# A change to a kernel

A Trainium2 kernel in Tile. Each change is traced through the code before it is run; then its result is given, and at the end why.

## The inputs

From the reference program:

~~~python
D_MODEL = 2048
BATCH = 1
SEQ = 512
DEPTH = 1
CONV_WIDTH = 3
CONV_GROUPS = 8
D_CONV = D_MODEL // 2
HGRN_HEADS = 8
HGRN_DK = 128
HGRN_DV = (D_MODEL // 2) // HGRN_HEADS
D_HGRN_K = HGRN_HEADS * HGRN_DK
D_HGRN_V = HGRN_HEADS * HGRN_DV
CHUNK = 64
D_FF = ((8 * D_MODEL // 3 + 255) // 256) * 256
N_MOD = 6
EPS = 1e-6
SPLITS = (D_CONV, D_CONV, D_CONV, D_HGRN_K, D_HGRN_K, D_HGRN_V, D_HGRN_V, D_MODEL, D_MODEL)
D_IN = sum(SPLITS)
kernel_name = "hybrid_conv_hgrn2_gated_merge_block"
_drawn_inputs = setup_inputs
def setup_inputs(seed: int = 0) -> dict:
    key = jax.random.key(seed)
    ks = jax.random.split(key, 20)
    def nrm(k, shape, fan_in):
        return jax.random.normal(k, shape, jnp.float32) * (fan_in ** -0.5)
    def gain(k, shape):
        return 1.0 + 0.02 * jax.random.normal(k, shape, jnp.float32)
    return {
        "x": jax.random.normal(ks[0], (BATCH, SEQ, D_MODEL), jnp.float32),
        "c": jax.random.normal(ks[1], (BATCH, D_MODEL), jnp.float32),
        "w_ada": nrm(ks[2], (DEPTH, D_MODEL, N_MOD * D_MODEL), D_MODEL) * 0.5,
        "b_ada": 0.02 * jax.random.normal(ks[3], (DEPTH, N_MOD * D_MODEL), jnp.float32),
        "norm_mix_g": gain(ks[4], (DEPTH, D_MODEL)),
        "w_in": nrm(ks[5], (DEPTH, D_MODEL, D_IN), D_MODEL),
        "conv_w": nrm(ks[6], (DEPTH, CONV_WIDTH, D_CONV), CONV_WIDTH),
        "lb_param": jax.random.normal(ks[7], (DEPTH + 1, D_HGRN_K), jnp.float32),
        "gnorm_g": gain(ks[8], (DEPTH, HGRN_DV)),
        "w_conv_out": nrm(ks[9], (DEPTH, D_CONV, D_MODEL), D_CONV),
        "w_hgrn_out": nrm(ks[10], (DEPTH, D_HGRN_V, D_MODEL), D_HGRN_V),
        "w_o": nrm(ks[11], (DEPTH, D_MODEL, D_MODEL), D_MODEL),
        "norm_ffn_g": gain(ks[12], (DEPTH, D_MODEL)),
        "w_ffn_gate": nrm(ks[13], (DEPTH, D_MODEL, D_FF), D_MODEL),
        "w_ffn_up": nrm(ks[14], (DEPTH, D_MODEL, D_FF), D_MODEL),
        "w_ffn_down": nrm(ks[15], (DEPTH, D_FF, D_MODEL), D_FF),
        "norm_final_g": gain(ks[16], (D_MODEL,)),
    }
def setup_inputs(seed=0):
    import zlib
    import numpy as np
    out = dict(_drawn_inputs(seed))
    spreads = {}
    factors = {'norm_mix_g': 7.437,
     'lb_param': 21.726,
     'gnorm_g': 200.0,
     'norm_ffn_g': 64.0,
     'norm_final_g': 24.111}
    for name, (base, spread) in spreads.items():
        noise = np.random.default_rng([zlib.crc32(name.encode()), seed]).standard_normal(out[name].shape)
        drawn = base * np.exp(spread * noise) if base else spread * noise
        out[name] = __import__('jax').numpy.asarray(drawn.astype(out[name].dtype))
    for name, factor in factors.items():
        out[name] = (out[name] * factor).astype(out[name].dtype)
    return out
~~~

## The kernel

This version passes the check below. Parts that the changes do not touch are left out, as marked.

~~~python
from contextlib import ExitStack
import concourse.bass as bass
import concourse.tile as tile
from concourse import mybir
from concourse._compat import with_exitstack
F32 = mybir.dt.float32
F32R = mybir.dt.float32r
U32 = mybir.dt.uint32
AF = mybir.ActivationFunctionType
ALU = mybir.AluOpType
P = 128
T = 512
D = 2048
KC = 16
EPS = 1e-6
LEVELS = (32, 16, 8, 4, 2, 1)
NLV = len(LEVELS) + 1
LOOK = 2
ULOOK = 2
DVE_BUDGET = 2.4
MODS_COST = 1.33
NS = 7
EARLY = 3
TD = 3
RAMP = 6
HCB = 5
COL_C = 0
COL_B = 16
COL_GM = 112
COL_GF = 128
COL_GL = 144
COL_GN = 160
COL_LB = 161
COL_CW = 177
NCOL = 201
GUARD_T = 2.0 ** -32
GUARD_A = 2.0 ** 64 - 2.0 ** 40
GUARD_C = -64.0 * 0.6931471805599453 / GUARD_A
@with_exitstack
def hybrid_block_kernel(ctx: ExitStack, tc: tile.TileContext, xt, cols, wam, war, wst, win, wco, who, wo, wg, wu, wd,
                        cf, out):
    nc = tc.nc
    cnt = [0]
    def nm(s):
        cnt[0] += 1
        return f"{s}{cnt[0]}"
    pp = ctx.enter_context(tc.tile_pool(name="persist", bufs=1, reuse_waits="tile"))
    xpool = ctx.enter_context(tc.tile_pool(name="xact", bufs=8, reuse_waits="tile"))
    s1 = ctx.enter_context(ExitStack())
    r1 = ctx.enter_context(ExitStack())
    cp = r1.enter_context(tc.tile_pool(name="const", bufs=1, side="right", reuse_waits="tile"))
    wmp = r1.enter_context(tc.tile_pool(name="wmod", bufs=2, side="right", reuse_waits="tile"))
    wp = s1.enter_context(tc.tile_pool(name="wts", bufs=3, reuse_waits="tile"))
    bpool = s1.enter_context(tc.tile_pool(name="actb", bufs=5, reuse_waits="tile"))
    opool = r1.enter_context(tc.tile_pool(name="acto", bufs=8, side="right", reuse_waits="tile"))
    hpool = s1.enter_context(tc.tile_pool(name="acth", bufs=16, reuse_waits="tile"))
    pools = {"x": xpool, "b": bpool, "o": opool, "h": hpool}
    def psum_pools(stack, *kinds):
        return [stack.enter_context(tc.tile_pool(name=f"{k}ps{nm('')}", bufs=n, space=bass.MemoryType.PSUM, reuse_waits="tile"))
                for k, n in kinds]
    ps1 = ctx.enter_context(ExitStack())
    psp = {}
    psp["mm"], psp["aux"] = psum_pools(ps1, ("mm", 3), ("aux", 2))
    def act(dt=F32, shape=(P, 2, T), g="b"):
        return pools[g].tile(list(shape), dt, tag="act" + g, name=nm(g))
    def aux(shape=(P, T)):
        return psp["aux"].tile(list(shape), F32, tag="aux", name=nm("x"))
    def mmt(shape=(P, 2, T)):
        return psp["mm"].tile(list(shape), F32, tag="mm", name=nm("m"))
    V, S, G, TE = nc.vector, nc.scalar, nc.gpsimd, nc.tensor
    cfs = cp.tile([P, 640 + 64 * NLV], F32, name="cfs")
    ones = pp.tile([P, P], F32, name="ones")
    col = pp.tile([P, NCOL], F32, name="col")
    nc.sync.dma_start(col, cols)
    nc.sync.dma_start(ones, cf[:, 0:128])
    nc.sync.dma_start(cfs, cf[:, 128:768 + 64 * NLV])
    ident = cfs[:, 0:128]
    rmask = cfs[:, 128:640]
    cms = cfs[:, 640:640 + 64 * NLV].bitcast(U32).rearrange("p (l j) -> p l j", j=64)
    csil = cp.tile([P, KC], F32, name="csil")
    modc = pp.tile([P, 96], F32, name="modc")
    lbc = cp.tile([P, 64], F32, name="lbc")
    smat = cp.tile([P, 2, 4, P], F32, name="smat")
    epsc = pp.tile([P, 1], F32, name="epsc")
    rt = pp.tile([P, T], F32, name="rt")
    accs = pp.tile([P, T], F32, name="accs")
    rowt = rt
    G.memset(epsc, EPS)
    def flat(t):
        return t.rearrange("p a b -> p (a b)")
    wlist = []
    wstate = {"dma": 0, "prep": 0, "use": 0, "raw": {}, "hl": {}}
    def w_dma():
        i = wstate["dma"]
        if i >= len(wlist):
            return
        raw = wp.tile([P, 1024], F32, tag="raw", name=nm("wr"))
        nw = wlist[i].shape[-1]
        nc.sync.dma_start(raw[:, 0:nw], wlist[i])
        wstate["raw"][i] = raw
        wstate["dma"] = i + 1
    def w_prep():
        i = wstate["prep"]
        if i >= len(wlist):
            return
        while wstate["dma"] <= i:
            w_dma()
        raw = wstate["raw"].pop(i)
        hi = wp.tile([P, 4, 256], F32R, tag="hi", name=nm("wh"))
        lo = wp.tile([P, 4, 256], F32R, tag="lo", name=nm("wl"))
        nw = wlist[i].shape[-1]
        S.copy(flat(hi)[:, 0:nw], raw[:, 0:nw])
        V.tensor_tensor(flat(lo)[:, 0:nw], raw[:, 0:nw], flat(hi)[:, 0:nw].bitcast(F32), op=ALU.subtract)
        wstate["hl"][i] = (hi, lo)
        wstate["prep"] = i + 1
    def next_w(look=LOOK):
        i = wstate["use"]
        while wstate["prep"] <= min(i + look, len(wlist) - 1):
            w_prep()
        while wstate["dma"] <= min(i + look + 1, len(wlist) - 1):
            w_dma()
        wstate["use"] = i + 1
        return wstate["hl"].pop(i)
    background = []
    slow = {"gen": None, "rate": 0.0, "credit": 0.0}
    def slow_step(used=0.0, k=None):
        slow["credit"] = min(max(slow["credit"] + slow["rate"] - used, -6.0), 6.0)
        while slow["gen"] is not None and (slow["credit"] >= MODS_COST or k == "all"):
            slow["credit"] -= MODS_COST
            try:
                next(slow["gen"])
            except StopIteration:
                slow["gen"] = None
    def bg(n=1):
        used = 0.0
        for _ in range(n):
            while background:
                try:
                    used += next(background[0]) or 0.0
                    break
                except StopIteration:
                    background.pop(0)
        slow_step(used)
    def drain():
        while background:
            bg()
    def split(src, g="b"):
        hi, lo = act(F32R, g=g), act(F32R, g=g)
        S.copy(flat(hi), flat(src))
        V.tensor_tensor(flat(lo), flat(src), flat(hi).bitcast(F32), op=ALU.subtract)
        return hi, lo
    def kslice(pairs, kc):
        hi, lo = pairs[kc // 2]
        return hi[:, kc % 2, :], lo[:, kc % 2, :]
    ALL = slice(0, T)
    HALF = (slice(0, T // 2), slice(T // 2, T))
    def mm3(ps, w, kc, n, a, first, last, tok=ALL):
        hi, lo = w
        ah, al = a[0][:, tok], a[1][:, tok]
        wh = hi[:, kc, n * P:(n + 1) * P]
        wl = lo[:, kc, n * P:(n + 1) * P]
        TE.matmul(ps, wh, ah, start=first, stop=False)
        TE.matmul(ps, wh, al, start=False, stop=False)
        TE.matmul(ps, wl, ah, start=False, stop=last)
    def proj(pairs, nkq, k0=0, nbg=1):
        ps = mmt()
        for kq in range(nkq):
            w = next_w()
            for kc in range(4):
                a = kslice(pairs, k0 + kq * 4 + kc)
                for n in range(2):
                    mm3(ps[:, n, :], w, kc, n, a, kq == 0 and kc == 0, kq == nkq - 1 and kc == 3)
            bg(nbg)
        return ps
    def proj_tok(pairs, tok, hook):
        ps = mmt()
        for kq in range(4):
            w = next_w()
            for kc in range(4):
                a = kslice(pairs, kq * 4 + kc)
                for n in range(2):
                    mm3(ps[:, n, tok], w, kc, n, a, kq == 0 and kc == 0, kq == 3 and kc == 3, tok)
            hook()
        return ps
    def rstd(ps, n, t, tok=ALL):
        S.activation(t[:, tok], ps, AF.Sqrt, bias=epsc, scale=1.0 / n)
        V.reciprocal(t[:, tok], t[:, tok])
        return t
    def bc2(a):
        return a.unsqueeze(1).to_broadcast([P, 2, T])
    def winblk(j):
        return [win[j, kq] for kq in range(4)]
    panels = [[24], [20, 4, 8], [24, 20, 4, 8], [24, 20, 4, 8], [24, 20, 4, 8]]
    for n in range(KC):
        g = n // 4
        wlist.append(wst[n][:, 0:512 if g else 768])
        if g and n % 4 < len(panels[g]):
            wlist.append(win[panels[g][n % 4], g - 1])
    wlist.extend(win[b, 3] for b in panels[4])
    wlist.extend(winblk(0))
    for hp in range(4):
        if hp:
            wlist.extend(winblk(12 + hp) + winblk(16 + hp) + winblk(24 + hp) + winblk(20 + hp))
        if hp < 3:
            wlist.extend(winblk(5 + hp) + winblk(9 + hp) + winblk(1 + hp))
    for j in range(8):
        wlist.extend(winblk(36 + j))
    for j in range(8):
        wlist.extend([who[j, kq] for kq in range(2)])
    for j in range(8):
        wlist.extend(winblk(28 + j) + [wco[j, kq] for kq in range(2)])
    for j in (0, 1, 2, 3, 4, 5, 6, 7, 6, 7):
        wlist.extend([wo[j, kq] for kq in range(4)])
    S.activation(csil, col[:, COL_C:COL_C + KC], AF.Silu)
    c32 = act()
# ... lines 216 to 219 left out
    for j in range(8):
# ... lines 221 to 223 left out
        S.activation(flat(sq), flat(xp), AF.Square)
        if accx is None:
            accx = sq
        else:
            V.tensor_tensor(flat(accx), flat(accx), flat(sq), op=ALU.add)
        xn.append(xp)
    ms = aux()
    for n in range(2):
        TE.matmul(ms, ones, accx[:, n, :], start=(n == 0), stop=(n == 1))
    rs = rstd(ms, D, rt)
    def mods_mm(n):
        aps = aux()
        for kq in range(4):
            wt = act(g="o")
            nc.sync.dma_start(flat(wt), wam[n, kq])
            wv = flat(wt).rearrange("p (k n) -> p k n", k=4)
            for k in range(4):
                TE.matmul(aps[32 * k:32 * k + 32, 0:256], c32v[:, kq * 4 + k, :], wv[:, k, :],
                          start=(kq == 0), stop=(kq == 3), skip_group_check=True)
        arow = smat[:, n % 2, 0:2, :].rearrange("p a b -> p (a b)")
        S.copy(arow, aps[:, 0:256])
        return arow
    def mods_h(n, arow):
        tps = aux()
        for i in range(2):
            TE.transpose(tps[:, i * P:(i + 1) * P], arow[:, i * P:(i + 1) * P], ident)
        scol = cp.tile([P, 6], F32, name=nm("scol"), tag="scol", bufs=3)
        V.tensor_reduce(scol[:, 0:2], tps[:, 0:256].rearrange("p (i q r) -> p i q r", q=4, r=32)[:, :, :, 0],
# ... lines 252 to 256 left out
        if e == 0:
            V.tensor_tensor(xn[j], xn[j], bc2(rs), op=ALU.mult)
            h.append((act(F32R, g="h"), act(F32R, g="h")))
        hh, hl = h[j]
        V.tensor_scalar(xn[j][:, e, :], xn[j][:, e, :], scol[:, 3:4], scol[:, 4:5], op0=ALU.mult, op1=ALU.add)
# ... lines 262 to 265 left out
    def v_block(ps, w, kq, first, last):
        hi, lo = w
        for kc in range(4):
            ah, al = kslice(h, kq * 4 + kc)
            f, l = first and kc == 0, last and kc == 3
            for t in range(4):
                ts_ = slice(t * P, (t + 1) * P)
                TE.matmul(ps[:, t, :], ah[:, ts_], hi[:, kc, :], start=f and t % 2 == 0, stop=False, skip_group_check=True)
                TE.matmul(ps[:, t, :], al[:, ts_], hi[:, kc, :], start=False, stop=False, skip_group_check=True)
                TE.matmul(ps[:, t, :], ah[:, ts_], lo[:, kc, :], start=False, stop=l, skip_group_check=True)
    def part_add(b, ps):
        if b not in part:
            part[b] = act(F32, (P, 4, 256) if b == 20 else (P, 2, T))
            S.copy(flat(part[b]), flat(ps))
        else:
            V.tensor_tensor(flat(part[b]), flat(part[b]), flat(ps), op=ALU.add)
    def panel(b, kq):
        w = next_w(1)
        if b == 20:
            ps = mmt((P, 4, 256))
            v_block(ps, w, kq, True, True)
        else:
            ps = mmt()
            for kc in range(4):
                a = kslice(h, kq * 4 + kc)
                for m in range(2):
                    mm3(ps[:, m, :], w, kc, m, a, kc == 0, kc == 3)
        part_add(b, ps)
# ... lines 294 to 322 left out
    def vproj():
        ps = mmt((P, 4, 256))
        for kq in range(4):
            v_block(ps, next_w(), kq, kq == 0, kq == 3)
            bg()
        return ps
    def evac_qfg(hp, pq, pf, pg):
        E = act(g="x")
        S.activation(flat(E), flat(pf), AF.Exp, scale=-1.0)
        q = act(g="x")
        S.activation(flat(q), flat(pq), AF.Silu)
        sg = act(g="x")
        S.activation(flat(sg), flat(pg), AF.Silu)
        return q, E, sg
    def evac_v(ps):
        v = act(F32, (P, 4, 256), g="x")
        S.copy(flat(v), flat(ps))
        return v
    o_t = []
    def late(a, lv):
        if lv == NLV - 1:
            return a
        m = LEVELS[lv]
        if len(a.shape) == 2:
            return a.rearrange("p (b j) -> p b j", j=2 * m)[:, :, m:2 * m]
        return a.rearrange("p c (b j) -> p c b j", j=2 * m)[:, :, :, m:2 * m]
    def core(hp, q, E, sg, v):
# ... lines 350 to 367 left out
        L = act(g="x")
# ... lines 369 to 371 left out
        for li in range(0, NLV, 2):
            xs = []
            for lv in range(li, min(li + 2, NLV)):
# ... lines 375 to 379 left out
                X = act()
# ... lines 381 to 389 left out
                V.tensor_tensor(Xv[:, :, m:2 * m], Xv[:, :, m:2 * m], qv[:, :, m:2 * m], op=ALU.mult)
                xs.append((X, X))
                yield 2.4
            for e in range(2):
                sp = aux((P, 2, 4, 64))
                for i, (xa, xb) in enumerate(xs):
                    for c in range(8):
                        pr = 64 * (c % 2)
                        tt = slice(c * 64, c * 64 + 64)
                        TE.matmul(late(sp[pr:pr + 64, i, c // 2, :], li + i), xa[:, e, tt], late(xb[:, e, tt], li + i),
                                  start=True, stop=True, skip_group_check=True)
                for i in range(len(xs)):
                    for pr in (0, 64):
                        mk = late(cms[pr:pr + 64, li + i, :], li + i)
# ... lines 404 to 407 left out
        EA = act(g="x")
        S.activation(flat(EA), flat(L), AF.Exp)
        EB = act(g="x")
# ... lines 411 to 414 left out
        gl = cp.tile([P, 24], F32, name=nm("gl"), tag="gl", bufs=2)
# ... lines 416 to 423 left out
        for e in range(2):
            sp = aux((P, 4, 64))
            for c in range(4):
                TE.matmul(sp[0:64, c, :], EB[:, e, c * 128:c * 128 + 64], EA[:, e, c * 128 + 64:c * 128 + 128],
                          start=True, stop=True, skip_group_check=True)
            S.copy(smat[0:64, e, :, 64:128], sp[0:64, :, :])
        yield 0.3
# ... lines 431 to 436 left out
        for e in range(2):
            tp = aux((P, 3, P))
            for c in range(3):
                TE.transpose(tp[:, c, :], EB[:, e, c * P:(c + 1) * P], ident)
            S.copy(kT[:, e, :, :], tp)
        yield 0.2
        for e in range(2):
            kvp = aux((P, 3, P))
            for c in range(3):
                TE.matmul(kvp[:, c, :], kT[:, e, c, :], v[:, c, e * P:(e + 1) * P], start=True, stop=True)
            V.tensor_copy(st[:, e, 0, :], kvp[:, 0, :])
            for c in (1, 2):
# ... lines 449 to 452 left out
        for e in range(2):
            op = aux((P, 4, P))
            for c in range(4):
                TE.matmul(op[:, c, :], v[:, c, e * P:(e + 1) * P], smat[:, e, c, :], start=True, stop=(c == 0))
                if c:
                    TE.matmul(op[:, c, :], st[:, e, c - 1, :], EA[:, e, c * P:(c + 1) * P], start=False, stop=True)
            V.tensor_copy(ot[:, e, :], op.rearrange("p c j -> p (c j)"))
            yield 0.6
# ... lines 461 to 463 left out
        for e in range(2):
            mp = aux()
            TE.matmul(mp, ones, sq[:, e, :], start=True, stop=True)
            r = rstd(mp, P, rr[:, e, :])
            V.scalar_tensor_tensor(ot[:, e, :], ot[:, e, :], col[:, COL_GN:COL_GN + 1], r, op0=ALU.mult, op1=ALU.mult)
# ... lines 469 to 472 left out
    u_dram = [nc.dram_tensor(f"u_scratch_{j}", (P, 2, T), F32).ap() for j in range(4)]
# ... lines 474 to 493 left out
    def mods():
        for md in range(4):
            for b in range(4):
                acc = act(F32, (P, T))
                for s in range(8):
                    wt = wmp.tile([P, 2, T], F32, tag="wm", name=nm("wm"))
# ... lines 500 to 507 left out
                    yield
                rp = aux()
                TE.matmul(rp[32 * b:32 * b + 32, :], ones[:, 0:32], acc, start=True, stop=True)
                S.copy(rowt[32 * b:32 * b + 32, :], rp[32 * b:32 * b + 32, :])
            tp = aux((P, 4, P))
            for j in range(4):
                TE.transpose(tp[:, j, :], rowt[:, j * P:(j + 1) * P], ident)
            c0 = 32 + 16 * md
            V.tensor_tensor(modc[:, c0:c0 + 16].rearrange("p (b j) -> p b j", j=4),
# ... lines 517 to 522 left out
    for hp in range(4):
        o_t.append(None)
        if hp:
            pq = proj(h, 4)
# ... lines 527 to 532 left out
        drain()
        background.append(core(hp, *qeg, v))
        if hp == 0:
            conv(0)
# ... lines 537 to 539 left out
    for j in range(8):
        ps = proj(h, 4, nbg=2)
        m = act(g="x")
        S.activation(flat(m), flat(ps), AF.Sigmoid)
        m_t.append(m)
    for j in range(8):
        ps = proj(o_t, 2)
        V.tensor_tensor(flat(m_t[j]), flat(m_t[j]), flat(ps), op=ALU.mult)
    u = []
    for j in range(4):
        y = act()
        nc.sync.dma_start(y, u_dram[j])
        u.append(split(y, "o"))
    mg = [None] * 8
    for j in range(8):
        ps = proj(h, 4)
        sa = act()
        S.activation(flat(sa), flat(ps), AF.Sigmoid)
        if j == 7:
            for i in range(7):
                mg[i] = split(m_t[i], "h")
        ps = proj(u, 2)
        V.tensor_tensor(flat(sa), flat(sa), flat(ps), op=ALU.mult)
        V.tensor_tensor(flat(m_t[j]), flat(m_t[j]), flat(sa), op=ALU.add)
        if j == 7:
            mg[j] = split(m_t[j], "h")
    def evac_x1(j, ps, gcol, tok, sqa=None, last=7):
        xp = x1[j]
        for e in range(2):
            n = gcol + 2 * j + e
            V.scalar_tensor_tensor(xp[:, e, tok], ps[:, e, tok], modc[:, n:n + 1], xp[:, e, tok], op0=ALU.mult, op1=ALU.add)
        if sqa is None:
            return None
        sq = sqa()
        S.activation(sq[:, :, tok], xp[:, :, tok], AF.Square)
        if j == 0:
            V.tensor_tensor(accs[:, tok], sq[:, 0, tok], sq[:, 1, tok], op=ALU.add)
        elif j < last:
            for e in range(2):
                V.tensor_tensor(accs[:, tok], accs[:, tok], sq[:, e, tok], op=ALU.add)
        return sq
    def stats_begin(m, tok):
        TE.matmul(m, ones, accs[:, tok], start=True, stop=False)
        return m
    def stats_fin(m, sqs, tok):
        for i, sq in enumerate(sqs):
            for n in range(2):
                TE.matmul(m, ones, sq[:, n, tok], start=False, stop=(n == 1 and i == len(sqs) - 1))
        return rstd(m, D, rt, tok)
    slow_step(k="all")
    r1.close()
    H = T // 2
    r2 = ctx.enter_context(ExitStack())
    wr2 = r2.enter_context(tc.tile_pool(name="wraw2", bufs=3, side="right", reuse_waits="tile"))
    r3 = ctx.enter_context(ExitStack())
    sap = r3.enter_context(tc.tile_pool(name="sacta", bufs=16, side="right", reuse_waits="tile"))
    ulist = []
    def upass(t, hpair, kinds):
        ulist.extend((t[hpair, kq], u, kinds[2 * kq + u]) for kq in range(4) for u in range(2))
    CLK = "C" * 8
    STK = "S" * NS + "C" * (8 - NS)
    passes = [(t, p) for p in range(22) for t in (wg, wu)]
    for half in range(2):
        for t, p in passes[:EARLY]:
            if (t, p) != (wu, 0):
                upass(t, p, CLK)
            elif half == 0:
                upass(t, p, "H" * 8)
    for i, (t, p) in enumerate(passes[EARLY:]):
        upass(t, p, "S" * RAMP + "C" * (8 - RAMP) if i == 0 else STK)
        if t is wg and p % 2 == 0 and p:
            ulist.extend((wd[j, p // 2 - 1], u, "D") for j in range(8) for u in range(2))
    ulist.extend((wd[j, 10], u, "D" if 2 * j + u < TD else "T") for j in range(8) for u in range(2))
    kept = []
    us = {"dma": 0, "prep": 0, "use": 0, "raw": {}, "hl": {}, "pool": None, "after": ()}
    def u_dma():
        i = us["dma"]
        src = ulist[i][0]
        raw = wr2.tile([P, 2, 4, P], F32, tag="raw", name=nm("ur"))
        nc.sync.dma_start(raw, src.rearrange("p (u b n) -> p u b n", u=2, b=4))
        us["raw"][i] = us["raw"][i + 1] = raw
        us["dma"] = i + 2
    sa = [[sap.tile([P, 2, H], F32R, tag="sa", name=nm("sa")) for _ in range(2)] for _ in range(8)]
    sb = []
    pend = []
    def pstep():
        while pend:
            try:
                next(pend[0])
                return
            except StopIteration:
                pend.pop(0)
    def pdrain():
        while pend:
            pstep()
    def a21(j):
        k = 2 * (NS - 1 - j)
        t = sb[NS - 1 - k // 8][k // 4 % 2]
        return t[:, 1 + k % 4, :], t[:, 2 + k % 4, :]
    def aop(j, e, half):
        if half == 0:
            t, i = sa[j], e
        elif j >= NS:
            t, i = sb[j], e
        elif e == 0:
            return a21(j)
        else:
            t, i = sb[j], 0
        return t[0][:, i, :], t[1][:, i, :]
    def h2_direct(j, half, temp):
        tok = HALF[half]
        y = temp()
        V.tensor_tensor(y[:, :, tok], x1[j][:, :, tok], rt[:, tok].unsqueeze(1).to_broadcast([P, 2, H]), op=ALU.mult)
        for e in range(2):
            n = 2 * j + e
            if j % 2 and half == 1:
                V.tensor_scalar(y[:, e, tok], y[:, e, tok], modc[:, 64 + n:65 + n], modc[:, 48 + n:49 + n],
                                op0=ALU.mult, op1=ALU.add)
            else:
                S.activation(y[:, e, tok], y[:, e, tok], AF.Identity, bias=modc[:, 48 + n:49 + n],
                             scale=modc[:, 64 + n:65 + n])
        if half == 0 or j >= NS:
            hi, lo = (sa if half == 0 else sb)[j]
            S.copy(hi, y[:, :, tok])
            V.tensor_tensor(lo, y[:, :, tok], hi.bitcast(F32), op=ALU.subtract)
        else:
            for e in range(2):
                hi, lo = aop(j, e, 1)
                S.copy(hi, y[:, e, tok])
                V.tensor_tensor(lo, y[:, e, tok], hi.bitcast(F32), op=ALU.subtract)
    def stats_a(sq):
        yield
        stats_fin(stats_begin(aux()[:, HALF[0]], HALF[0]), (sq,), HALF[0])
        for j in range(8):
            h2_direct(j, 0, act)
            yield
    x1 = []
    for j in range(8):
        xp = act(g="x")
        nc.sync.dma_start(xp, xt[j])
        x1.append(xp)
        if j < 6:
            evac_x1(j, proj(mg, 4), 32, ALL, act)
    for i, tok in enumerate(HALF):
        for j in (6, 7):
            ps = proj_tok(mg, tok, pstep)
            if j == 7 and i == 1:
                break
            sq = evac_x1(j, ps, 32, tok, act)
        if i == 0:
            pend.append(stats_a(sq))
            for _ in range(3):
                u_dma()
    psB = ps
    pdrain()
    s1.close()
    s2 = ctx.enter_context(ExitStack())
    wp2 = s2.enter_context(tc.tile_pool(name="wts2", bufs=3, reuse_waits="tile"))
    hcp = s2.enter_context(tc.tile_pool(name="hc", bufs=HCB, reuse_waits="tile"))
    tmp = s2.enter_context(tc.tile_pool(name="evt", bufs=2, reuse_waits="tile"))
    s2s = s2.enter_context(ExitStack())
    sbp = s2s.enter_context(tc.tile_pool(name="sactb", bufs=2 * NS, reuse_waits="tile"))
    clp = s2s.enter_context(tc.tile_pool(name="sactc", bufs=2 * (8 - NS), reuse_waits="tile")) if NS < 8 else None
    for j in range(8):
        sb.append([sbp.tile([P, 5, H], F32R, tag="sb", name=nm("sb")) if j < NS else
                   clp.tile([P, 2, H], F32R, tag="sc", name=nm("sc")) for _ in range(2)])
    def hc(dt=F32, shape=(P, 2, T)):
        return hcp.tile(list(shape), dt, tag="hc", name=nm("hc"))
    def u_prep():
        i = us["prep"]
        while us["dma"] <= i:
            u_dma()
        _, u, kind = ulist[i]
        raw = us["raw"].pop(i)[:, u, :, :]
        pool = us["pool"] if kind == "T" else wp2
        shp = [P, 4, P] if kind == "T" else [P, 7, P]
        if kind == "H":
            k = len(kept)
            t = sb[k // 2][k % 2]
            hi, lo = (t[:, 1 + 2 * b:3 + 2 * b, :].rearrange("p a (c n) -> p (a c) n", n=P) for b in range(2))
            kept.append((hi, lo))
        else:
            hi = pool.tile(shp, F32R, tag="hi", name=nm("uh"))
            lo = pool.tile(shp, F32R, tag="lo", name=nm("ul"))
        if kind == "S":
            S.copy(hi[:, 0:3, :], raw[:, 1:4, :])
            sm = wp2.tile([P, 4, P], F32, tag="sm", name=nm("us"), bufs=2)
            V.tensor_tensor(sm[:, 0:2, :], raw[:, 1:3, :], raw[:, 0:1, :].to_broadcast([P, 2, P]), op=ALU.subtract)
            V.tensor_tensor(sm[:, 2, :], sm[:, 1, :], raw[:, 1, :], op=ALU.add)
            V.tensor_tensor(sm[:, 3, :], raw[:, 3, :], sm[:, 2, :], op=ALU.subtract)
            S.copy(hi[:, 3:7, :], sm)
            V.tensor_tensor(lo[:, 0:3, :], raw[:, 1:4, :], hi[:, 0:3, :].bitcast(F32), op=ALU.subtract)
            V.tensor_tensor(lo[:, 3:7, :], sm, hi[:, 3:7, :].bitcast(F32), op=ALU.subtract)
        else:
            with ExitStack() as order:
                for ins in us["after"] if i >= len(ulist) - 12 else ():
                    order.enter_context(tc.issue_after(ins.ins))
                S.copy(hi[:, 0:4, :], raw)
                V.tensor_tensor(lo[:, 0:4, :], raw, hi[:, 0:4, :].bitcast(F32), op=ALU.subtract)
        us["hl"][i] = (hi, lo)
        us["prep"] = i + 1
    def u_ahead(n=ULOOK):
        i = us["use"]
        for k in range(i, min(i + n + 1, len(ulist))):
            if ulist[k][2] == "T" and us["pool"] is None:
                break
            if us["prep"] <= k:
                u_prep()
        while us["dma"] <= min(i + n + 3, len(ulist) - 2):
            u_dma()
    def next_u():
        i = us["use"]
        u_ahead()
        us["use"] = i + 1
        return us["hl"].pop(i)
    def m3(ps, wh, wl, ah, al, first, last):
        TE.matmul(ps, wh, ah, start=first, stop=False, skip_group_check=True)
        TE.matmul(ps, wh, al, start=False, stop=False, skip_group_check=True)
        return TE.matmul(ps, wl, ah, start=False, stop=last, skip_group_check=True)
    def h2_sums(j):
        y = hc(F32, (P, 4, H))
        hi, lo = aop(j, 0, 1)
# ... lines 762 to 773 left out
    def cl_unit(w, j, half, o0, o1, first, last):
        hi, lo = w
        for e in range(2):
            ah, al = aop(j, e, half)
            for o, b in ((o0, 1 + 2 * e), (o1, 2 * e)):
                m3(o, hi[:, b, :], lo[:, b, :], ah, al, first and e == 0, last and e == 1)
    def cl_pass(half, ws=None):
        ps = mmt()
        for j in range(8):
            if ws is None:
                w = next_u()
            else:
                u_ahead(min(j, ULOOK - 1))
                w = ws[j]
            cl_unit(w, j, half, ps[:, 0, HALF[half]], ps[:, 1, HALF[half]], j == 0, j == 7)
            pstep()
        return ps
    PROD = ((0, 0, 0), (1, 1, 2), (2, 4, 5), (3, 5, 4), (4, 2, 6), (5, 3, 3), (6, 6, 1))
    def st_pass(ns=NS):
        ps = psp["st"].tile([P, 8, H], F32, tag="st", name=nm("st"))
        for j in range(8):
            w = next_u()
            if j < ns:
                hi, lo = w
                for o, a_, b_ in PROD:
                    t, i = (sa[j], a_) if a_ < 2 else (sb[j], a_ - 2)
                    m3(ps[:, o, :], hi[:, b_, :], lo[:, b_, :], t[0][:, i, :], t[1][:, i, :],
                       j == 0 and o % 2 == 0, j == 7)
            else:
                cl_unit(w, j, 0, ps[:, 1, :], ps[:, 6, :], False, j == 7)
                cl_unit(w, j, 1, ps[:, 4, :], ps[:, 7, :], False, j == 7)
            pstep()
        pdrain()
        return ps
    def st_evac(ps, c):
        m1 = tmp.tile([P, H], F32, tag="m1", name=nm("e"))
        u3 = tmp.tile([P, H], F32, tag="u3", name=nm("e"))
# ... lines 811 to 818 left out
        V.tensor_tensor(c[:, 1, 0:H], ps[:, 6, :], c[:, 1, 0:H], op=ALU.add)
        if NS < 8:
            V.tensor_tensor(c[:, 1, H:T], ps[:, 7, :], c[:, 1, H:T], op=ALU.add)
        yield
    hid = {}
    def gate_evac(p, ps, c):
        yield from st_evac(ps, c)
        S.activation(flat(c), flat(c), AF.Silu)
        yield
    def up_evac(p, ps, cg):
        c = hc()
        yield from st_evac(ps, c)
        V.tensor_tensor(flat(c), flat(c), flat(cg), op=ALU.mult)
        yield
        yield from hid_split(p, c)
    def hid_split(p, c):
        hi, lo = hc(F32R), hc(F32R)
        S.copy(flat(hi), flat(c))
        yield
        V.tensor_tensor(flat(lo), flat(c), flat(hi).bitcast(F32), op=ALU.subtract)
        hid[p] = (hi, lo)
        yield
    def down(hd, ps):
        for u in range(2):
            hi, lo = next_u()
            hv = hi.rearrange("p a b -> p (a b)")[:, 0:512].rearrange("p (k n) -> p k n", k=2)
            lv = lo.rearrange("p a b -> p (a b)")[:, 0:512].rearrange("p (k n) -> p k n", k=2)
            for k in range(2):
                for n in range(2):
                    ns = slice(n * P, (n + 1) * P)
                    m3(ps[:, n, :], hv[:, k, ns], lv[:, k, ns], hd[u][0][:, k, :], hd[u][1][:, k, :],
                       u == 0 and k == 0, u == 1 and k == 1)
            pstep()
    def ev_x1(j, ps):
        evac_x1(j, ps, 80, ALL)
        yield
    def stats_b():
        sqB = evac_x1(7, psB, 32, HALF[1], hc)
        stats_fin(stats_begin(aux()[:, HALF[1]], HALF[1]), (sqB,), HALF[1])
        yield
        for j in range(8):
            h2_direct(j, 1, hc)
            yield
            yield
    def sums(js):
        for j in js:
            yield from h2_sums(j)
            yield
    pend.append(stats_b())
    cgs = {}
    for half in range(2):
        tok = HALF[half]
        psu = None
        if half == 1:
            psu = cl_pass(1, kept)
        for t, p in passes[:EARLY]:
            if t is wg:
                ps = cl_pass(half)
                if half == 0:
                    cgs[p] = hc()
                S.activation(cgs[p][:, :, tok], ps[:, :, tok], AF.Silu)
            if p == 0 and (t is wg) == (half == 1):
                ps = psu if half == 1 else cl_pass(0)
                V.tensor_tensor(cgs[p][:, :, tok], cgs[p][:, :, tok], ps[:, :, tok], op=ALU.mult)
                if half == 1:
                    pend.append(hid_split(p, cgs.pop(p)))
        pdrain()
        if half == 0:
            pend.append(sums(range(NS - 2)))
    pend.append(sums(range(NS - 2, min(RAMP, NS))))
    ps1.close()
    ps2 = ctx.enter_context(ExitStack())
    psp["st"] = ps2.enter_context(tc.tile_pool(name="stps", bufs=2, space=bass.MemoryType.PSUM, reuse_waits="tile"))
    for i, (t, p) in enumerate(passes[EARLY:]):
        ps = st_pass(NS if i else RAMP)
        if i == 0:
            pend.append(sums(range(min(RAMP, NS), NS)))
        if t is wg:
            cgs[p] = hc()
            pend.append(gate_evac(p, ps, cgs[p]))
        else:
            if p < 21:
                pend.append(up_evac(p, ps, cgs.pop(p)))
        if t is wg and p % 2 == 0 and p:
            hd = [hid.pop(p - 2), hid.pop(p - 1)]
            for j in range(8):
                if j % 2 == 0:
                    dps = psp["st"].tile([P, 4, T], F32, tag="st", name=nm("st"))
                pj = dps[:, 2 * (j % 2):2 * (j % 2) + 2, :]
                down(hd, pj)
                pend.append(ev_x1(j, pj))
            pdrain()
    s2s.close()
    r3.close()
    us["pool"] = ctx.enter_context(tc.tile_pool(name="tailw", bufs=16, reuse_waits="tile"))
    obp = ctx.enter_context(tc.tile_pool(name="tailo", bufs=3, reuse_waits="tile"))
    def up_last(p, ps, cg):
        c = hc()
        hi, lo = hc(F32R), obp.tile([P, 2, T], F32R, tag="lo", name=nm("lo"), bufs=1)
        hid[p] = (hi, lo)
        def fin(tok):
            V.tensor_tensor(c[:, :, tok], c[:, :, tok], cg[:, :, tok], op=ALU.mult)
            return (S.copy(hi[:, :, tok], c[:, :, tok]),
                    V.tensor_tensor(lo[:, :, tok], c[:, :, tok], hi[:, :, tok].bitcast(F32), op=ALU.subtract))
        m1 = tmp.tile([P, H], F32, tag="m1", name=nm("e"))
        u3 = tmp.tile([P, H], F32, tag="u3", name=nm("e"))
        S.copy(m1, ps[:, 0, :])
        V.tensor_tensor(c[:, :, 0:H], ps[:, 1:3, :], m1.unsqueeze(1).to_broadcast([P, 2, H]), op=ALU.add)
        V.tensor_tensor(u3, ps[:, 3, :], c[:, 1, 0:H], op=ALU.add)
        V.tensor_tensor(c[:, 1, 0:H], ps[:, 5, :], c[:, 1, 0:H], op=ALU.add)
        V.tensor_tensor(c[:, 1, 0:H], ps[:, 6, :], c[:, 1, 0:H], op=ALU.add)
        us["after"] = fin(HALF[0])
        with ExitStack() as order:
            for ins in us["after"]:
                order.enter_context(tc.issue_after(ins.ins))
            V.tensor_tensor(c[:, :, H:T], ps[:, 4:6, :], u3.unsqueeze(1).to_broadcast([P, 2, H]), op=ALU.add)
            if NS < 8:
                V.tensor_tensor(c[:, 1, H:T], ps[:, 7, :], c[:, 1, H:T], op=ALU.add)
            fin(HALF[1])
    up_last(21, ps, cgs.pop(21))
    hd = [hid.pop(20), hid.pop(21)]
    def sq_t():
        return obp.tile([P, 2, T], F32, tag="sq", name=nm("sq"))
    def out_half(j):
        return obp.tile([P, 2, H], F32, tag="ob", name=nm("ob"), bufs=14)
    ws = []
    def tail_w(j, u):
        while len(ws) <= 2 * j + u:
            ws.append(next_u())
        return ws[2 * j + u]
    def tail_mm(ps, j, u, tok, fresh=True, to=None):
        hi, lo = tail_w(j, u)
        hv = hi[:, 0:4, :].rearrange("p a b -> p (a b)").rearrange("p (k n) -> p k n", k=2)
        lv = lo[:, 0:4, :].rearrange("p a b -> p (a b)").rearrange("p (k n) -> p k n", k=2)
        for k in range(2):
            for n in range(2):
                ns = slice(n * P, (n + 1) * P)
                ins = m3(ps[:, n, to or tok], hv[:, k, ns], lv[:, k, ns], hd[u][0][:, k, tok], hd[u][1][:, k, tok],
                         fresh and u == 0 and k == 0, u == 1 and k == 1)
        return ins
    st = psp["st"].tile([P, 4, T], F32, tag="st", name=nm("st"))
    for u in range(2):
        for j in range(4):
            tail_mm(st[:, 2 * (j % 2):2 * (j % 2) + 2, :], j, u, HALF[0], j < 2, HALF[j // 2])
    ps2.close()
    psp["aux"], psp["mm"] = psum_pools(ctx, ("aux", 2), ("mm", 3))
    def tail_stats(sqs, tok):
        stats_fin(stats_begin(aux()[:, tok], tok), sqs, tok)
    def emit_out(j, ob, tok):
        V.tensor_tensor(ob, ob, rt[:, tok].unsqueeze(1).to_broadcast([P, 2, H]), op=ALU.mult)
        nc.sync.dma_start(out[j][:, :, tok], ob)
    done = None
    for tok in HALF:
        outs = []
        for j in range(8):
            if tok is HALF[0] and j < 4:
                ps = st[:, 2 * (j % 2):2 * (j % 2) + 2, HALF[j // 2]]
            else:
                ps = mmt()
                for u in range(2):
                    ins = tail_mm(ps, j, u, tok)
            if j == 1 and done is not None:
                with tc.issue_after(ins.ins):
                    tail_stats(*done)
            sqs = (sqs if j == 7 else ()) + (evac_x1(j, ps, 80, tok, sq_t, 6),)
            ob = out_half(j)
            outs.append(ob)
            for e in range(2):
                n = 2 * j + e
                S.activation(ob[:, e, :], x1[j][:, e, tok], AF.Copy, scale=col[:, COL_GL + n:COL_GL + n + 1])
            if done is not None:
                for k in {2: (0, 1), 3: (2, 3), 4: (4, 5), 5: (6, 7)}.get(j, ()):
                    emit_out(k, done_outs[k], HALF[0])
        done, done_outs = (sqs, tok), outs
    tail_stats(*done)
    for j in range(8):
        emit_out(j, outs[j], HALF[1])
def _layout(inputs):
    import numpy as np
    def colm(v):
        return np.asarray(v).reshape(-1, P).T
    def wtile(w, n=256, k=4):
        K, N = w.shape
        r = w.reshape(K // (P * k), k, P, N // n, n).transpose(3, 0, 2, 1, 4)
        return np.ascontiguousarray(r).reshape(N // n, K // (P * k), P, k * n)
# ... lines 1004 to 1022 left out
    for nm_, w in (("wg", g["w_ffn_gate"][0]), ("wu", g["w_ffn_up"][0])):
        r = w.reshape(4, 2, 2, P, 22, 2, P)
        q = np.empty((22, 4, P, 2, 4, P), np.float32)
        for b, (e, n) in enumerate(((0, 1), (0, 0), (1, 1), (1, 0))):
            q[:, :, :, :, b, :] = r[:, :, e, :, :, n, :].transpose(3, 0, 2, 1, 4)
        a[nm_] = q.reshape(22, 4, P, 1024)
    a["wd"] = wtile(g["w_ffn_down"][0])
    cf = np.zeros((P, 768 + 64 * NLV), np.float32)
    cf[:, 0:128] = 1.0
# ... lines 1032 to 1034 left out
    t = np.arange(64)[None]
    for i, m in enumerate(LEVELS):
        cf[:, 768 + 64 * i:832 + 64 * i] = (s // (2 * m) == t // (2 * m)) & (s % (2 * m) < m) & (t % (2 * m) >= m)
    cf[:, 768 + 64 * (NLV - 1):] = s == t
    a["cf"] = cf
    return a
def kernel(**inputs):
# ... lines 1042 to 1045 left out
    from concourse.bass_utils import run_bass_kernel_spmd as _run
    nc = _bacc.Bacc("TRN2", target_bir_lowering=False, num_devices=1)
    arrays, args = {}, []
    for name, a in _layout(inputs).items():
        a = _np.ascontiguousarray(a)
        arrays[f"in_{name}_dram"] = a
        args.append(nc.dram_tensor(f"in_{name}_dram", a.shape, _mybir.dt.from_np(a.dtype), kind="ExternalInput").ap())
    args.append(nc.dram_tensor("out_0_dram", (8, P, 2, T), F32, kind="ExternalOutput").ap())
# ... lines 1054 to 1059 left out
~~~

## The check

Each version is built for the chip and then run in the instruction-level simulator with its race detector on. The run must end, and the outputs must be finite and agree with the reference within bounds. A version can fail by a data race, a semaphore race, a deadlock, NaN or inf, wrong values, a read of memory that it has not written, or a refusal by the build. The simulator fills memory that was never written with NaN and refuses most reads of bytes that still belong to an earlier tile. Tile gives a tile its slot at its first write; tiles of one tag take their slots in the order in which the code first writes them, while other ready work may be reordered; a deadlock over slots is found when the kernel is built. The race detector takes semaphore waits and drains, with what follows from them, as order. Queue order serves between TensorE's matmuls and transposes, except in the row-tile case below; on another engine it does not order a compute instruction's write after an earlier compute instruction's read, whatever the distance. It also counts as data races, when nothing orders them, two engines on one PSUM bank and 32-partition quadrant, reads included; two matmuls from different row tiles of one tiling mode into one bank and quadrant; and two Pool instructions in which different Q7 cores both read or both write the same 16 partitions, the cores being counted from each operand's start partition. A wait on an engine's compute instruction covers its earlier compute instructions. Most reads of SBUF or PSUM bytes last written under another tensor's name are refused, padding included.

## Change 1, to the kernel above

~~~diff
--- before.py
+++ after.py
@@ -21,7 +21,7 @@
 MODS_COST = 1.33
 NS = 7
 EARLY = 3
-TD = 3
+TU = 3
 RAMP = 6
 HCB = 5
 COL_C = 0
@@ -609,15 +609,21 @@
         upass(t, p, "S" * RAMP + "C" * (8 - RAMP) if i == 0 else STK)
         if t is wg and p % 2 == 0 and p:
             ulist.extend((wd[j, p // 2 - 1], u, "D") for j in range(8) for u in range(2))
-    ulist.extend((wd[j, 10], u, "D" if 2 * j + u < TD else "T") for j in range(8) for u in range(2))
+    tail0 = len(ulist)
+    torder = [(j, 0) for j in range(TU)] + [(j, 1) for j in range(TU)] + [(j, u) for j in range(TU, 8) for u in range(2)]
+    ulist.extend((wd[j, 10], u, "D" if i < 4 else "T") for i, (j, u) in enumerate(torder))
     kept = []
     us = {"dma": 0, "prep": 0, "use": 0, "raw": {}, "hl": {}, "pool": None, "after": ()}
     def u_dma():
         i = us["dma"]
-        src = ulist[i][0]
+        src = ulist[i][0] if i < tail0 else wd[(i - tail0) // 2, 10]
         raw = wr2.tile([P, 2, 4, P], F32, tag="raw", name=nm("ur"))
         nc.sync.dma_start(raw, src.rearrange("p (u b n) -> p u b n", u=2, b=4))
-        us["raw"][i] = us["raw"][i + 1] = raw
+        if i < tail0:
+            us["raw"][i] = us["raw"][i + 1] = raw
+        else:
+            for u in range(2):
+                us["raw"][tail0 + torder.index(((i - tail0) // 2, u))] = raw
         us["dma"] = i + 2
     sa = [[sap.tile([P, 2, H], F32R, tag="sa", name=nm("sa")) for _ in range(2)] for _ in range(8)]
     sb = []
@@ -707,7 +713,7 @@
         return hcp.tile(list(shape), dt, tag="hc", name=nm("hc"))
     def u_prep():
         i = us["prep"]
-        while us["dma"] <= i:
+        while i not in us["raw"]:
             u_dma()
         _, u, kind = ulist[i]
         raw = us["raw"].pop(i)[:, u, :, :]
@@ -941,11 +947,11 @@
         return obp.tile([P, 2, T], F32, tag="sq", name=nm("sq"))
     def out_half(j):
         return obp.tile([P, 2, H], F32, tag="ob", name=nm("ob"), bufs=14)
-    ws = []
+    ws = {}
     def tail_w(j, u):
-        while len(ws) <= 2 * j + u:
-            ws.append(next_u())
-        return ws[2 * j + u]
+        while (j, u) not in ws:
+            ws[torder[len(ws)]] = next_u()
+        return ws[j, u]
     def tail_mm(ps, j, u, tok, fresh=True, to=None):
         hi, lo = tail_w(j, u)
         hv = hi[:, 0:4, :].rearrange("p a b -> p (a b)").rearrange("p (k n) -> p k n", k=2)
@@ -958,7 +964,7 @@
         return ins
     st = psp["st"].tile([P, 4, T], F32, tag="st", name=nm("st"))
     for u in range(2):
-        for j in range(4):
+        for j in range(TU):
             tail_mm(st[:, 2 * (j % 2):2 * (j % 2) + 2, :], j, u, HALF[0], j < 2, HALF[j // 2])
     ps2.close()
     psp["aux"], psp["mm"] = psum_pools(ctx, ("aux", 2), ("mm", 3))
@@ -971,7 +977,7 @@
     for tok in HALF:
         outs = []
         for j in range(8):
-            if tok is HALF[0] and j < 4:
+            if tok is HALF[0] and j < TU:
                 ps = st[:, 2 * (j % 2):2 * (j % 2) + 2, HALF[j // 2]]
             else:
                 ps = mmt()
~~~

### Trace

1. Hunks in order.
- `TD = 3` becomes `TU = 3`.
- `ulist` tail: new `tail0` and `torder`; the sixteen `wd[j, 10]` units are reordered; the first four are kind "D" (pool `wp2`, tags "hi" and "lo"), the rest "T" (pool `tailw`).
- `u_dma`: source and keys of `us["raw"]` for tail units; pool `wr2`, tag "raw", 3 slots.
- `u_prep`: the loop condition becomes `i not in us["raw"]`.
- `tail_w`: `ws` becomes a dict filled in `torder` order.
- Early tail loop: `range(TU)` into the PSUM tile `st` of shape `[P, 4, T]`.
- Final loop: `j < TU` reads `st`; j=3 now takes `mmt()`.

2. Order and kinds. `torder` = (0,0), (1,0), (2,0), (0,1), (1,1), (2,1), (3,0), (3,1), ... (7,1). Write t for `tail0`. Units t..t+3, that is (0,0), (1,0), (2,0), (0,1), are "D". Units t+4..t+15 are twelve "T". Before the change `2 * j + u < TD` gave three "D" and thirteen "T". Every earlier `extend` adds units in pairs, so t is even and `us["dma"]` lands on t exactly.

3. Does each unit get its weights? DMA number d, at `i = t + 2d`, loads `wd[d, 10]` and files it under `torder.index((d, u))`. d=0 gives keys t, t+3. d=1 gives t+1, t+4. d=2 gives t+2, t+5. d=3 gives t+6, t+7. d=7 gives t+14, t+15. `u_prep` takes `u` from `ulist[i]` and slices `[:, u, :, :]`, so key t+3 reads half 1 of `wd[0, 10]`, matching (0,1). The last DMA is at t+14, which the bound `len(ulist) - 2` admits. The loop `while i not in us["raw"]` ends because each key is filed once and popped once.

4. Do three "raw" slots suffice? Call the raws R0..R7. R0 is read by preps t and t+3, R1 by t+1 and t+4, R2 by t+2 and t+5. R3 needs R0's slot and so needs prep t+3 finished. The DMA loop issues up to `i + n + 3`: R2 (index t+4) at use t-1, R3 (t+6) at use t+1, R4 at use t+3. Raw tiles alone close no cycle; R3 hangs on prep t+3.

5. When the preps are traced. `u_ahead` preps k in `range(i, i + 3)`. The last `st_pass` (wu, p=21) uses t-8..t-1. At use t-2 it preps t, and at use t-1 it preps t+1. At use t, after `us["pool"]` is set, `tail_w(0, 0)` preps t+2. At use t+1, `tail_w(1, 0)` preps t+3. For "D" the line `pool = us["pool"] if kind == "T" else wp2` picks `wp2`, opened with `bufs=3`, and the `hi` and `lo` tiles pass no other `bufs`.

6. Lifetimes of the "D" tiles. `tail_w` returns `ws[j, u]` on every call. The final loop runs `for tok in HALF`. For `HALF[1]` the condition `tok is HALF[0] and j < TU` is false, so every j runs `tail_mm(ps, j, u, tok)` for both u. The `hi` and `lo` of (0,0), (1,0), (2,0) and (0,1) are therefore last read in the `HALF[1]` trip, at j=0, 1, 2 and 0.

7. Slot count of tag "hi" in `wp2`. Unit t takes the slot of t-3, t+1 that of t-2, and t+2 that of t-1. Each of those frees after its `st_pass` matmuls. All three slots then hold (0,0), (1,0), (2,0). The passing version stopped here, with `TD = 3` equal to `bufs=3`. Unit t+3, (0,1), is a fourth tile of the tag, and its first write is `S.copy(hi[:, 0:4, :], raw)`. Can any of the three holders be released before (0,1) is needed?

8. Holder (0,0). Its last reads are the `HALF[1]`, j=0, u=0 matmuls into a `psp["mm"]` tile with 3 slots. The mm tiles in write order are `HALF[0]` j=3, 4, 5, 6, 7, then `HALF[1]` j=0 as the sixth. Tiles of one tag are first written in code order, so the j=3 tile of `HALF[0]` is written first. Its first matmul reads `ws[3, 0]`, unit t+6, prepared from R3. R3 needs a free raw slot:
- R0 frees only after prep t+3, the blocked one.
- R1 frees after prep t+4, a "T" prep in `tailw`, which needs no `wp2` slot.

If Tile hands R3 any free slot, R1's slot serves, which corrects step 4: the raw chain alone does not prove a cycle.

9. A firmer chain. `psp["mm"]` and `psp["aux"]` open after `ps2.close()` and total 2 + 6 = 8 banks. `stps` held two slots of 4 banks each, so the new tiles reuse its banks. The four banks under the final `st` tile free only after `evac_x1` reads j=0, 1, 2. The j=0 read depends on `tail_mm(..., 0, 1, ...)`, which needs `ws[0, 1]`. At most two mm slots can lie outside `st`. That alone lets mm tiles rotate, so the evacuations decide.

10. Evacuation chain. In `evac_x1(j, ps, 80, tok, sq_t, 6)`, `sq = sqa()` takes a tile of tag "sq" from `obp`, and these are first written in code order. The first is j=0 of `HALF[0]`: `S.activation(sq[:, :, tok], xp[:, :, tok], AF.Square)` reads `x1[0]` after the `scalar_tensor_tensor` that reads `st`, and so after the (0,1) matmuls. That blocks "sq" and "ob" writes, but an mm tile is released by its `scalar_tensor_tensor` reads alone, which for j=3..7 touch `x1[j]` and `modc`. Release of (0,0) therefore turns on the `HALF[1]`, j=0 matmuls being issued ahead of the (0,1) matmuls of the early loop.

11. Is that reordering open? The `HALF[1]` j=0 matmuls with u=0 read `ws[0, 0]` and `hd[0]`, and write the sixth mm tile. This needs R3..R7 to rotate through the two raw slots left and j=3..7 to pass through the mm slots outside `st`. The printed pools carry `reuse_waits="tile"`, and the Trainium skill does not say how that assigns slots. With slots taken in rotation, R3 waits for R0 and the third mm tile waits on banks of `st`, both behind prep t+3. An escape needs TensorE to run about five whole output blocks ahead of code order. The printed lines show four `wp2` tiles live together from use t+1 to the `HALF[1]` trip, against three slots.

12. Remaining places. In `st`, j=0 uses banks 0-1, columns 0:256, with `fresh`. j=1 uses banks 2-3 with `fresh`. j=2 uses banks 0-1, columns 256:512, without start. The Trainium skill page "PSUM — Partial Sum Buffer" states that a first matmul clears the bits of the whole bank, so j=2 overwrites on its first write and then adds. `evac_x1` slices `ps[:, e, tok]` with `tok` 0:256 on the 256-column view, in range. j=3 is computed in full through `mmt()`. `tailw` needs twelve of its sixteen slots. `len(ulist) - 12` now marks exactly the "T" preps, and `us["after"]` depends only on `up_last`. The partly omitted functions are not touched by the diff.

13. Weighing. Indices, weights and PSUM bits hold. The one fault is the fourth "D" unit: (0,1) needs a `wp2` slot whose holders are read again only in the `HALF[1]` trip, behind the matmuls that need (0,1). The escape of step 11 is narrow. The forecast is a slot deadlock, found when the kernel is built.

Verdict before the run: it deadlocks (chance of passing: 8 in 100).

### Result

The version deadlocked.

~~~text
DeadlockException: Deadlock detected!
Tile uh3321_25700 (needed by I-25702, InstTensorCopy from kernel.py::743) is waiting for a slot of tag 'hi' of pool 'wts2' (bufs=3); all of that tag's slots are held by uh3308_25601, uh3310_25626, uh3319_25684.
If the tiles on a line above must be live at the same time, raise bufs= for their tag or give some of them another tag.
  line 1060, in kernel: with _tile.TileContext(nc) as tc:
~~~

## Trying a fix

Step 7 found it: `uh3321_25700` is unit (0,1), the fourth "D" tile of tag `hi` in `wts2` (bufs=3); `uh3308_25601`, `uh3310_25626` and `uh3319_25684` hold (0,0), (1,0), (2,0). Making (0,1) a "T" unit keeps the new order and needs no larger pool.

~~~diff
--- before.py
+++ after.py
@@ -612,5 +612,5 @@
     tail0 = len(ulist)
     torder = [(j, 0) for j in range(TU)] + [(j, 1) for j in range(TU)] + [(j, u) for j in range(TU, 8) for u in range(2)]
-    ulist.extend((wd[j, 10], u, "D" if i < 4 else "T") for i, (j, u) in enumerate(torder))
+    ulist.extend((wd[j, 10], u, "D" if i < 3 else "T") for i, (j, u) in enumerate(torder))
     kept = []
     us = {"dma": 0, "prep": 0, "use": 0, "raw": {}, "hl": {}, "pool": None, "after": ()}
~~~

Three "D" units fit the three slots of `hi` and of `lo`; thirteen "T" units fit the sixteen of `tailw`. Unit (0,1) is prepared at use t+1, after `us["pool"]` is set and before the DMA of R3 is written, so R0's raw slot frees in order. The `len(ulist) - 12` bound leaves (0,1) unordered, as it left the first "T" unit of the passing version. A second fault hidden in the new order is the remaining risk, and a small one. Chance of passing: 91 in 100.

The patched version passed the check.

The run confirms the count: three "D" units of the new order build and pass. The match of tiles to units follows from the counter in `nm`: the eight names between `uh3310` and `uh3319` are the "ul" tile of unit t+1, the raw tile R2, five tiles in `up_last`, and `st`, so `uh3319` is unit t+2 and `uh3321` is unit t+3. The patch cures the fault and adds no explicit order; it gives up only (0,1) as a "D" unit. `TU`, `torder` and the early loop stay. The patched version was not run on a chip. No further place needs mending.

## Why change 1 failed

Tiles of one tag that must be live together cannot outnumber `bufs`. The need comes from `tail_w`, which keeps every unit in `ws` for the `HALF[1]` trip; the limit comes from the pool that `u_prep` picks by kind. In the original kernel `2 * j + u < TD` with `TD = 3` held the kept "D" units at the pool's three slots. The change put a literal 4 in its place.

On a chip. The build stops while the instructions are being ordered, so no program exists and nothing reaches a chip.

On a chip. The build stops while the instructions are being ordered, so no program exists and nothing reaches a chip.

The trace in hindsight. Steps 6 and 7 decided it: four "D" units kept for the `HALF[1]` trip, against three slots.

Steps 4, 8, 9 and 11 leaned on how Tile assigns "raw" and PSUM slots. "R3 needs R0's slot" was withdrawn in step 8, and the message names tag 'hi' alone. The result settles the doubt of steps 10 and 11: the build did not escape by issuing the `HALF[1]` matmuls early.

The failing version never reached the simulator, so its result tests neither the weights of step 3 nor the PSUM writes of step 12. The patched version ran those lines unchanged and its outputs agreed with the reference. Step 12's "twelve of its sixteen slots" becomes thirteen there, and `len(ulist) - 12` leaves the first "T" unit out.

To carry over. When a change alters how many tiles of one tag are kept, or for how long, find the last read of each, including later loop trips that reuse it, and count the tiles of that tag that must be live together against `bufs`.
